# A change to a kernel

A Trainium2 kernel in raw Bass. Each change is traced through the code before it is run; then its result is given, and at the end why.

## The inputs

From the reference program:

~~~python
D_MODEL = 1024
BATCH = 1
SEQ = 512
DEPTH = 2
GRID_W = 64
CTX_LEN = 256
HEAD_DIM = 64
A_HEADS = 8
A_KV_HEADS = 2
A_GROUP = A_HEADS // A_KV_HEADS
A_BLOCK = 128
ROPE_THETA = 10000.0
B_HEADS = 8
NA_ROWS = 8
NA_COLS = 16
C_GROUPS = 4
C_GROUP_W = 128
BRANCH_W = 512
N_BRANCH = 3
D_FF = -(-8 * D_MODEL // (3 * 256)) * 256
IN_SIZES = (A_HEADS * HEAD_DIM, A_KV_HEADS * HEAD_DIM, A_KV_HEADS * HEAD_DIM,
            B_HEADS * HEAD_DIM, B_HEADS * HEAD_DIM, B_HEADS * HEAD_DIM,
            C_GROUPS * C_GROUP_W, N_BRANCH * D_MODEL)
IN_SPLITS = tuple(sum(IN_SIZES[:i + 1]) for i in range(len(IN_SIZES) - 1))
D_IN = sum(IN_SIZES)
DEEPNORM_ALPHA = (2.0 * DEPTH) ** 0.25
DEEPNORM_BETA = (8.0 * DEPTH) ** -0.25
LN_EPS = 1e-6
RMS_EPS = 1e-6
kernel_name = 'hybrid_gqa_natten_fnet_dit_block'
_drawn_inputs = setup_inputs
def setup_inputs(seed: int = 0) -> dict:
    key = jax.random.key(seed)
    ks = jax.random.split(key, 18)
    def nrm(k, shape, s):
        return jax.random.normal(k, shape, jnp.float32) * s
    D = D_MODEL
    return {
        'x': nrm(ks[0], (BATCH, SEQ, D), 1.0),
        'c': nrm(ks[1], (BATCH, D), 1.0),
        'ctx': nrm(ks[2], (BATCH, CTX_LEN, D), 1.0),
        'c_ctx': nrm(ks[3], (D,), 1.0),
        'w_ada': nrm(ks[4], (DEPTH, D, 6 * D), 0.5 * D ** -0.5),
        'b_ada': nrm(ks[5], (DEPTH, 6 * D), 0.02),
        'w_in': nrm(ks[6], (DEPTH, D, D_IN), D ** -0.5),
        'q_norm': 1.0 + nrm(ks[7], (DEPTH, HEAD_DIM), 0.02),
        'k_norm': 1.0 + nrm(ks[8], (DEPTH, HEAD_DIM), 0.02),
        'rpb': nrm(ks[9], (DEPTH, B_HEADS, 2 * NA_ROWS - 1, 2 * NA_COLS - 1), 0.2),
        'w_branch': nrm(ks[10], (DEPTH, N_BRANCH, BRANCH_W, D), BRANCH_W ** -0.5),
        'w_out': nrm(ks[11], (DEPTH, D, D), D ** -0.5 * DEEPNORM_BETA),
        'ln1_g': 1.0 + nrm(ks[12], (DEPTH, D), 0.02),
        'ln1_b': nrm(ks[13], (DEPTH, D), 0.02),
        'w_gu': nrm(ks[14], (DEPTH, D, 2 * D_FF), D ** -0.5),
        'w_down': nrm(ks[15], (DEPTH, D_FF, D), D_FF ** -0.5 * DEEPNORM_BETA),
        'ln2_g': 1.0 + nrm(ks[16], (DEPTH, D), 0.02),
        'ln2_b': nrm(ks[17], (DEPTH, D), 0.02),
    }
def setup_inputs(seed=0):
    import zlib
    import numpy as np
    out = dict(_drawn_inputs(seed))
    spreads = {}
    factors = {'ctx': 7.433,
     'c_ctx': 3.058,
     'b_ada': 5.739,
     'q_norm': 27.648,
     'k_norm': 26.454,
     'rpb': 24.152}
    for name, (base, spread) in spreads.items():
        noise = np.random.default_rng([zlib.crc32(name.encode()), seed]).standard_normal(out[name].shape)
        drawn = base * np.exp(spread * noise) if base else spread * noise
        out[name] = __import__('jax').numpy.asarray(drawn.astype(out[name].dtype))
    for name, factor in factors.items():
        out[name] = (out[name] * factor).astype(out[name].dtype)
    return out
~~~

## The kernel

This version passes the check below. Parts that the changes do not touch are left out, as marked.

~~~python
import concourse.bass as bass
from concourse import mybir
import math
import numpy as np
F32 = mybir.dt.float32
F32R = mybir.dt.float32r
I32 = mybir.dt.int32
ALU = mybir.AluOpType
ACT = mybir.ActivationFunctionType
AX = mybir.AxisListType
DEPTH = 2
D = 1024
LAT, CTX = 512, 256
P = 128
KD = D // P
LT, CT = LAT // P, CTX // P
ALLT = LT + CT
TOK = LAT + CTX
HALF = TOK // 2
HD = 64
HEADS = 8
KV_A = 2
GRID_W, ROWS, WIN = 64, 8, 16
# ... lines 24 to 30 left out
LEAD = 4
ALPHA = (2.0 * DEPTH) ** 0.25
EPS = 1e-6
QSCALE = HD ** -0.5
MASKED = -1e30
# ... lines 36 to 40 left out
ADA_UNITS = 6 * D // P
# ... lines 42 to 44 left out
FILL_STEPS = 3 * KD
BIAS_HALF = BIAS_W // 2
SCORES_AT = ((0, 1024), (0, 768))
# ... lines 48 to 54 stand in the diff
PRIME = 8
ADA_WINDOWS = {("fourier_in", 0): (18, 42), ("values", 0): (42, 48)}
ADA_BESIDE = {("gate_up", 0): (48, 4), ("down", 0): (60, 4), ("gate_up", 1): (72, 3), ("down", 1): (81, 4),
              ("gate_up", 2): (93, 1)}
ADA_PER_PAIR = 6
ADA_FIRST = 18
# ... lines 61 to 67 stand in the diff
class Phase:
    def __init__(self, kind, layer, tiles, unit, units, part=None):
        self.kind, self.layer, self.tiles, self.unit, self.units, self.part = kind, layer, tiles, unit, units, part
        self.width = tiles * P
        self.first, self.chunks = 0, 0
        self.groups = ()
        self.at = {}
def plan():
    phases, unit = [], 0
    def add(kind, layer, tiles, units=0, part=None):
# ... lines 78 to 83 left out
    def add_part(name, layer, part, lead=0):
        first, chunks = PARTS[part]
# ... lines 86 to 110 left out
    for ph in phases:
        ph.at = dict(counts)
# ... lines 113 to 119 left out
def stays(ph, g, i):
    return ph.kind == "bridge" and i >= len(ph.groups[g]) - 2
# ... lines 122 to 126 left out
    return (ph.layer, 0, 0) if ph.kind == "modulate" else (ph.layer, 1, 3) if ph.part == 0 else (ph.layer + 1, 0, 0)
def ends(ph):
    return ph.layer == DEPTH - 1 and ph.part == 1
# ... lines 130 to 143 stand in the diff
            odd = sum(len(tiles) // 2 for tiles in ph.groups)
            got.update({"normed": t - odd, "normed_odd": odd, "turned": n * KD, "h_val": n * KD,
                        "h_hi": n * KD // 2, "h_hi_odd": n * KD // 2, "h_lo": n * KD})
        if ph.part == 0:
            lead = n * LEAD
            got.update({"projected": n * KD, "silu": lead, "hidden": lead, "hidden_hi": lead, "hidden_lo": lead})
        else:
            got["summed"] = n * KD
            if not last:
                got["evacuated"] = KB
# ... lines 154 to 179 left out
def build(nc, x_in, ctx_in, cond, cond_cols, w_first, w_ada, b_ada, stream, qk_gain, norm_rows, bias, ident_in,
          rope_in, dft_ch, dft_lat, dft_ctx, scratch, cond_scratch, out):
    phases, n_units = plan()
    base = (nc.sbuf_base + 63) // 64 * 64
    end = nc.sbuf_top
# ... lines 185 to 196 left out
    h_hi = sb("h_hi", [P, KD, TOK], F32R)
    h_lo = sb("h_lo", [P, KD, TOK], F32R)
# ... lines 199 to 205 left out
    neg_mean = sb("neg_mean", [P, 2, ALLT])
    square_s = sb("square_s", [P, 2, ALLT])
    NH_A = HEADS + KV_A
    var_s = sb("var_s", [P, ALLT * NH_A])
    std_s = sb("std_s", [P, ALLT * NH_A])
    inv_s = sb("inv_s", [P, ALLT * NH_A])
    tmp_s = sb("tmp_s", [P, ALLT * NH_A])
    shift_s = sb("shift_s", [P, ALLT])
# ... lines 214 to 220 left out
    R = cursor[0]
# ... lines 222 to 262 left out
    silu_g = sb("silu_g", [P, 2, TOK], at=R)
# ... lines 264 to 271 left out
    ps = nc.alloc_psum_tensor("ps", [P, 8, 512], F32)
# ... lines 273 to 291 left out
    def S(name):
        if name not in sems:
            sems[name] = nc.alloc_semaphore(name)
        return sems[name]
# ... lines 296 to 299 left out
    def after(ph, n=1):
# ... lines 301 to 303 left out
    def at(ph, name):
        return ph.at.get(name, 0) + (PRIME if name in PRIMED else 0)
# ... lines 306 to 315 left out
    with block:
# ... lines 317 to 450 left out
        def _(act):
# ... lines 452 to 457 left out
            nc.scalar.activation(cond_rows[:, :], cond_rows[:, :], ACT.Silu).then_inc(S("cond_ready"), 1)
# ... lines 459 to 478 left out
            def row_tile(ph, g, i, second):
                t = ph.groups[g][i]
                return span(ROWS_BANK[i % 2], D) if not second and stays(ph, g, i) else xr[:, t, :]
            def squares(ph, g, second, some=slice(None)):
                tiles, of = ph.groups[g], xn_first if ph.kind == "first_norm" else xn
                base = (2 - ends(ph)) * len(ph.groups[0]) * g + second * len(tiles) * (ph.kind == "bridge")
                for i, t in list(enumerate(tiles))[some]:
                    act.wait_ge(S("mean_ready"), at(ph, "mean_ready") + base + i + 1)
                    if second and ph.kind == "bridge":
                        act.wait_ge(S("shifted"), at(ph, "shifted") + len(ph.groups[0]) * g + i + 1)
                    nc.scalar.activation(of[:, slot_of(ph, g, i), :], row_tile(ph, g, i, second), ACT.Square, bias=neg_mean[:, second, t:t + 1],
# ... lines 490 to 499 stand in the diff
            def store(ph, g):
                for i, t in enumerate(ph.groups[g]):
                    act.wait_ge(S("shifted"), at(ph, "shifted") + len(ph.groups[0]) * g + i + 1)
                    dst = out[t, :, :] if ends(ph) else scratch[2 * ph.layer + ph.part + 1, t, :, :]
                    act.dma_start(dst, xr[:, t, :]).then_inc(S("stored"), 16)
            def modulated(ph, g, k):
                layer, part, m = modulated_into(ph)
                a, b = columns_of(ph.groups[g])
                if k == 0:
                    act.wait_ge(S("mods_ready"), MODS_READY[layer, part])
                act.wait_ge(S("turned"), at(ph, "turned") + KD * g + k + 1)
                for x, y, c in by_condition(a, b):
                    some = turned_columns(ph, k, x - a, y - a)
                    last = nc.scalar.activation(some, some, ACT.Identity,
                                                scale=mods_v[:, layer, m + 1, k, c:c + 1],
                                                bias=mods_v[:, layer, m, k, c:c + 1])
                last.then_inc(S("h_val"), 1)
                if k % 2:
                    act.wait_ge(S("h_val"), at(ph, "h_val") + KD * g + k + 1)
                    nc.scalar.activation(h_hi[:, k, a:b], turned_columns(ph, k, 0, b - a), ACT.Copy).then_inc(S("h_hi_odd"), 1)
            def rows_of_input(t):
                return x_in[t * P:(t + 1) * P, :] if t < LT else ctx_in[(t - LT) * P:(t - LT + 1) * P, :]
            def first_norm(ph):
                for t in range(ALLT):
                    if t == ALLT // 2:
                        act.wait_ge(S("first_used"), 1)
                    act.dma_start(xr[:, t, :], rows_of_input(t)).then_inc(S("loaded"), 16)
# ... lines 527 to 555 left out
            def tokens_a(ph):
                bridge = after(ph, -1) if ph.layer else None
                banks, u = token_banks(ph), ph.unit
# ... lines 559 to 588 left out
            def query_parts(ph, c):
                w = ph.width
                for x in range(2):
                    rows = slice(HD * x, HD * x + HD)
                    last = nc.scalar.activation(halves(q_st[1][c][x][rows, 0:w], w), product(qk_bank(c, 0), w, rows), ACT.Copy,
                                                scale=QSCALE)
# ... lines 595 to 779 left out
            def bridge(ph):
                lead = ph.part == 0
                def projected(g, k):
                    a, b = columns_of(ph.groups[g])
                    bank = (KD * g + k) % PRODUCT_BANKS
                    for x, y, c in by_condition(a, b):
                        last = nc.scalar.activation(acc[:, k, x:y], ps[:, bank, x - a:y - a], ACT.Copy,
                                                    scale=mods_v[:, ph.layer, 2, k, c:c + 1])
                    last.then_inc(S("projected"), 1)
                def produced(g, k):
                    u = ph.unit + KD * g + k
                    act.wait_ge(S("unit_done"), u + 1)
                    if u + 2 < n_units:
                        split(u + 2, k % 2)
                    if lead:
                        projected(g, k)
                def gated(g, c):
# ... lines 797 to 803 stand in the diff
                        unit_done(u, n % 2, (lambda: gated(g, n // 2)) if n % 2 == 0 else None)
                        return
# ... lines 806 to 811 stand in the diff
                for k in range(KD):
                    produced(0, k)
                if lead:
# ... lines 815 to 855 stand in the diff
                    for n in range(KB):
                        consumed(0, n)
                        if n == 0:
                            squares(ph, 1, 0)
                        elif n == 2:
                            squares(ph, 1, 1)
                    applied(ph, 1)
                    store(ph, 1)
                if ends(ph):
                    act.wait_ge(S("stored"), at(ph, "stored") + 16 * ph.tiles)
            def gate_up(ph):
                with act.Fori(0, ph.chunks // 2) as i:
                    for c in range(2):
                        def use():
                            act.wait_ge(S("hidden"), at(ph, "hidden") + 2 * i + c - 1)
                            nc.scalar.activation(halves(silu_g[:, c, 0:ph.width], ph.width), product(chunk_bank(ph, c), ph.width), ACT.Silu
                                                 ).then_inc(S("silu"), 1)
# ... lines 873 to 883 left out
        def _(dve):
            prime(dve, ("branch_read", "merged", "hidden", "summed", "added", "ada_used"))
            def ada_three(kind, n):
                for s in range(ADA_SLOTS):
                    dve.wait_ge(ada_ready[s], 16 * (n - ADA_FIRST // ADA_SLOTS) + 16)
                    u = ADA_SLOTS * n + s
                    for c, done in enumerate(("ada_half", "ada_used")):
# ... lines 891 to 894 left out
                        nc.vector.scalar_tensor_tensor(
                            ada_unused[kind][:, :], ada_raw[kind][:, s, :], 1.0, ada_cond[kind][:, c, :],
                            ALU.mult, ALU.mult, accum_out=mods[:, bass.ds(u, 1), c]).then_inc(S(done), 1)
# ... lines 898 to 901 left out
            def ada_window(kind, layer):
                first, end = ADA_WINDOWS[kind, layer]
                n = list(ADA_WINDOWS).index((kind, layer)) + 1
                dve.wait_ge(S("cond_loaded"), 32 + 16 * n)
                with dve.Fori(first // ADA_SLOTS, end // ADA_SLOTS) as i:
                    ada_three(kind, i)
                dve.wait_ge(S("ada_used"), PRIME - ADA_FIRST + end)
                ada_biased(first, end, mods[:, first:end, :])
# ... lines 910 to 954 stand in the diff
                def tile_mean(i):
                    dve.wait_ge(S("added"), at(ph, "added") + base + i + 1)
                    mean(ph, 0, tiles[i])
                for i, t in enumerate(tiles):
                    dve.wait_ge(S("rows_turned"), at(ph, "rows_turned") + base + i + 1)
                    rows = span(ROWS_BANK[i % 2], D)
                    nc.vector.scalar_tensor_tensor(rows if stays(ph, g, i) else xr[:, t, :], xr[:, t, :], ALPHA, rows, ALU.mult, ALU.add,
                                                   accum_out=sum_s[:, 0, t:t + 1]).then_inc(S("added"), 1)
# ... lines 963 to 974 stand in the diff
                def shift(i):
                    t = tiles[i]
                    dve.wait_ge(S("scaled"), at(ph, "scaled") + base + i + 1)
                    scaled = span(ROWS_BANK[i % 2], D) if stays(ph, g, i) else xn[:, slot_of(ph, g, i), :]
                    nc.vector.scalar_tensor_tensor(xr[:, t, :], scaled, inv_s[:, t:t + 1],
                                                   ln_rows[:, 1, :], ALU.mult, ALU.add,
                                                   accum_out=sum_s[:, 1, t:t + 1]).then_inc(S("shifted"), 1)
                def tile_mean(i):
# ... lines 983 to 1001 stand in the diff
                    t = tiles[i]
                    nc.vector.tensor_scalar(of[:, slot_of(ph, g, i), :], xr[:, t, :], inv_s[:, ALLT + t:ALLT + t + 1],
                                            shift_s[:, t:t + 1], ALU.mult, ALU.add).then_inc(S("normed_odd"), 1)
            def parts_of_h(ph, g):
                a, b = columns_of(ph.groups[g])
                def low(k):
                    nc.vector.tensor_tensor(h_lo[:, k, a:b], turned_columns(ph, k, 0, b - a), h_hi[:, k, a:b].bitcast(F32), ALU.subtract
                                            ).then_inc(S("h_lo"), 1)
                for k in range(0, KD, 2):
                    n = (KD * g + k) // 2 + 1
                    dve.wait_ge(S("h_val"), at(ph, "h_val") + KD * g + k + 1)
                    nc.vector.tensor_copy(h_hi[:, k, a:b], turned_columns(ph, k, 0, b - a)).then_inc(S("h_hi"), 1)
                    dve.wait_ge(S("h_hi"), at(ph, "h_hi") + n)
# ... lines 1015 to 1017 left out
            def first_norm(ph):
                dve.wait_ge(S("loaded"), 16 * ALLT)
                for t in range(ALLT):
                    nc.vector.tensor_reduce(sum_s[:, 1, t:t + 1], xr[:, t, :], axis=AX.X, op=ALU.add
                                            ).then_inc(S("summed_x"), 1)
# ... lines 1023 to 1029 stand in the diff
                for s in (1, 4):
                    nc.vector.tensor_scalar(bias_v[:, :, s, :], bias_v[:, :, s, :], 1.0, None, ALU.add
                                            ).then_inc(S("bias_raised"), 1)
                dve.wait_ge(S("bias_raised"), 2)
# ... lines 1034 to 1041 left out
            def tokens_a(ph):
# ... lines 1043 to 1045 left out
                step = chain("rope_step", at(ph, "rope_step"))
# ... lines 1047 to 1064 left out
            def rotate(ph):
                step = chain("rope_step", at(ph, "rope_step") - ROTATE_STEPS)
# ... lines 1067 to 1073 left out
                for t in range(ALLT):
# ... lines 1075 to 1082 left out
                    for a, b, g in parts:
                        for quarter in range(2):
                            def of(v, q):
                                return v.rearrange("p h (a q d) -> p h a q d", a=2, q=2)[:, :, :, q, :]
# ... lines 1087 to 1281 left out
            def chunk_of_hidden(ph, n, c, count, a, b, bank, wide):
                w = b - a
                hi = hid_hi[:, bass.ds(n, 1), a:b].rearrange("p a b -> p (a b)")
                lo = hid_lo[:, bass.ds(n, 1), a:b].rearrange("p a b -> p (a b)")
                up = product(bank, w) if wide else ps[:, bank, 0:w]
                def shaped(x):
                    return halves(x, w) if wide else x
                dve.wait_ge(S("silu"), at(ph, "silu") + count + 1)
                nc.vector.tensor_tensor(up, shaped(silu_g[:, c, 0:w]), up, ALU.mult).then_inc(S("hidden"), 1)
                dve.wait_ge(S("hidden"), at(ph, "hidden") + count + 1)
                nc.vector.tensor_copy(shaped(hi), up).then_inc(S("hidden_hi"), 1)
                dve.wait_ge(S("hidden_hi"), at(ph, "hidden_hi") + count + 1)
                nc.vector.tensor_tensor(shaped(lo), up, shaped(hi.bitcast(F32)), ALU.subtract).then_inc(S("hidden_lo"), 1)
# ... lines 1295 to 1301 left out
            def bridge(ph):
                lead = ph.part == 0
                def produced(g, k):
                    a, b = columns_of(ph.groups[g])
                    bank = (KD * g + k) % PRODUCT_BANKS
                    dve.wait_ge(S("unit_done"), ph.unit + KD * g + k + 1)
                    summed(ph, k, [(acc[:, k, x:y], ps[:, bank, x - a:y - a], mods_v[:, ph.layer, 5, k, c:c + 1])
                                   for x, y, c in by_condition(a, b)])
# ... lines 1310 to 1327 stand in the diff
                    consumed(0, 3)
                    for c in range(LEAD):
                        consumed(1, c)
                    return
                for k in range(KD):
# ... lines 1333 to 1354 stand in the diff
                beside = ada_beside(ph)
                if beside and beside[0] == ADA_UNITS:
                    dve.wait_ge(S("cond_loaded"), 32 + 16 * (len(ADA_WINDOWS) + 1))
                def pair(i, ada):
                    for c in range(2):
                        n = 2 * i + c
                        if ada and ph.first:
                            ada_three("gate_up", beside[0] // ADA_SLOTS + n)
                        elif ada and c:
# ... lines 1364 to 1366 left out
                loaded = beside[1] // (2 if ph.first else 1) if beside else 0
                for i in range(loaded):
                    pair(i, True)
                if (ph.kind, ph.part) == list(ADA_BESIDE)[-1] and beside:
                    end = DEPTH * ADA_UNITS
                    dve.wait_ge(S("ada_used"), PRIME + end - ADA_FIRST)
# ... lines 1373 to 1377 left out
            def down(ph):
                beside, w = ada_beside(ph), ph.width
# ... lines 1380 to 1393 left out
            for ph in phases:
                if (ph.kind, ph.layer) in ADA_WINDOWS and ph.kind != "values":
                    ada_window(ph.kind, ph.layer)
                work = {"first_norm": first_norm, "modulate": modulate, "tokens_a": tokens_a, "values": values,
# ... lines 1398 to 1403 left out
        def _(pe):
# ... lines 1405 to 1438 left out
            def group_columns(u, s, bank, x_hi, x_lo, k_tiles, a, b, ready=lambda k: None, between=lambda k: None):
                for k in range(k_tiles):
                    weights_ready(u, k * P)
                    ready(k)
                    for name in TERMS:
                        w, x = term(name, s, x_hi, x_lo)
                        last = nc.tensor.matmul(ps[:, bank, 0:b - a], w[:, s, k * P:(k + 1) * P], x[:, k, a:b],
                                                start=k == 0 and name == TERMS[0], stop=k == k_tiles - 1 and name == TERMS[-1])
                    between(k)
                return last
# ... lines 1449 to 1461 left out
            def h_ready(ph, g):
                def ready(k):
                    pe.wait_ge(S("h_lo"), at(ph, "h_lo") + KD * g + k + 1)
                return ready
            def turn_columns(ph, g):
                def between(k):
# ... lines 1468 to 1478 left out
            def turn_rows(ph, g):
                chunks, base = ("projected", "summed")[ph.part], len(ph.groups[0]) * g
# ... lines 1481 to 1490 left out
            def fourier_in(ph):
                pe.wait_ge(S("h_lo"), at(ph, "h_lo") - 3)
                ready = h_ready(after(ph, -1), 0)
                for j in range(KB):
                    columns(ph, ph.unit + j, j % 2, fixed(2 * j, True), h_hi, h_lo, KD, ready=ready).then_inc(S("unit_done"), 1)
            def token_rows(u, s, tiles, cols, banks, kk_first, per, free, between=lambda k: None):
                for kk in range(per):
                    k = kk_first + kk
                    weights_ready(u, kk * cols)
                    for t in range(tiles):
# ... lines 1501 to 1508 left out
                        between(kk * tiles + t)
                last.then_inc(S("unit_done"), 1)
            def tokens_a(ph):
                banks, u, first = token_banks(ph), ph.unit, 0
                for units, tiles, cols in ((4, ph.tiles, 512), (2, ALLT, 256)):
                    def free(t):
                        n = first + t
                        if banks[n] in banks[:n]:
                            held = max(m for m in range(n) if banks[m] == banks[n])
# ... lines 1518 to 1523 stand in the diff
                    if ph.layer and cols == 256:
                        for k in range(KD):
                            h_ready(after(ph, -1), 1)(k)
                    for j in range(units):
                        between = turn_columns(after(ph, -1), 1) if ph.layer and cols == 512 and j == 1 else lambda k: None
                        token_rows(u + j, j % 2, tiles, cols, banks[first:], j * per, per, free, between)
                    u += units
                    first += tiles
            def values(ph):
                pe.wait_ge(S("branch_read"), at(ph, "branch_read") - 3)
                columns(ph, ph.unit, 0, fixed(qk_bank(0, 1), True), h_hi, h_lo, KD, width=TOK).then_inc(S("unit_done"), 1)
                pe.wait_ge(S("branch_read"), at(ph, "branch_read") - 2)
                columns(ph, ph.unit + 1, 1, fixed(qk_bank(0, 0), ph.width > LAT), h_hi, h_lo, KD).then_inc(S("unit_done"), 1)
# ... lines 1537 to 1583 left out
            def o_ready(ph):
                def ready(k):
# ... lines 1586 to 1592 left out
            def merge_a(ph):
                for c in range(KD):
# ... lines 1595 to 1599 left out
                    last = columns(ph, u, u % 2, fixed(bank, ph.width > LAT), o_sb[:, :, 0, :], o_sb[:, :, 1, :], KB, first=KB * (c % 2),
                                   ready=o_ready(ph))
# ... lines 1602 to 1766 left out
            def bridge(ph):
                lead = ph.part == 0
                made = ("projected", "summed")[ph.part]
                x_hi, x_lo, k_tiles = (y_hi, y_lo, KD) if lead else (hid_hi, hid_lo, PARTS[-1][1])
                def ready(k):
# ... lines 1772 to 1774 left out
                        pe.wait_ge(S("hidden_lo"), at(ph, "hidden_lo") - k_tiles + k + 1)
                def produced(g, n, between=lambda k: None):
                    a, b = columns_of(ph.groups[g])
                    m = KD * g + n
                    if m >= PRODUCT_BANKS:
                        pe.wait_ge(S(made), at(ph, made) + m - PRODUCT_BANKS + 1)
                    group_columns(ph.unit + m, n % 2, m % PRODUCT_BANKS, x_hi, x_lo, k_tiles, a, b, ready, between
                                  ).then_inc(S("unit_done"), 1)
# ... lines 1783 to 1790 left out
                if ends(ph):
                    pe.wait_ge(S("shifted"), at(ph, "shifted") + len(ph.groups[0]))
# ... lines 1793 to 1795 left out
                if not lead:
                    for n in range(KB):
                        m = 2 * KD + n
                        if n < PRODUCT_BANKS:
                            pe.wait_ge(S("summed"), at(ph, "summed") + m - PRODUCT_BANKS + 1)
                        else:
                            pe.wait_ge(S("evacuated"), at(ph, "evacuated") + n - PRODUCT_BANKS + 1)
                        group_columns(first + n, n % 2, m % PRODUCT_BANKS, h_hi, h_lo, KD, 0, LAT,
                                      h_ready(ph, 0) if n == 0 else lambda k: None).then_inc(S("unit_done"), 1)
                        if n == 0:
                            turn_rows(ph, 1)
                    return
                for g, tiles in enumerate(ph.groups):
# ... lines 1809 to 1828 stand in the diff
                pe.wait_ge(S("summed"), at(ph, "summed") - 1)
                with pe.Fori(0, ph.chunks // 2) as i:
                    for c in range(2):
                        u, bank, wide = ph.unit + 4 * i + 2 * c, chunk_bank(ph, c), ph.width > LAT
                        pe.wait_ge(S("silu"), at(ph, "silu") + 2 * i + c - 1)
                        if c and ph.first:
                            pe.wait_ge(S("hidden_lo"), at(ph, "hidden_lo"))
                        columns(ph, u, 0, fixed(bank, wide), h_hi, h_lo, KD).then_inc(S("unit_done"), 1)
                        pe.wait_ge(S("summed"), at(ph, "summed"))
                        pe.wait_ge(S("hidden_lo"), at(ph, "hidden_lo") + 2 * i + c - 1)
                        columns(ph, u + 1, 1, fixed(bank + 2, wide), h_hi, h_lo, KD).then_inc(S("unit_done"), 1)
            def down(ph):
                chunks = PARTS[ph.part][1]
                def ready(k):
                    pe.wait_ge(S("hidden_lo"), at(ph, "hidden_lo") - chunks + k + 1)
                with pe.Fori(0, KD // 2) as i:
                    for s in range(2):
                        pe.wait_ge(S("summed"), at(ph, "summed") + 2 * i + s - 1)
                        columns(ph, ph.unit + 2 * i + s, s, fixed(2 * s, ph.width > LAT), hid_hi, hid_lo, chunks,
                                ready=ready).then_inc(S("unit_done"), 1)
            for ph in phases:
                work = {"first_norm": first_norm, "modulate": modulate, "fourier_in": fourier_in, "tokens_a": tokens_a,
                        "fourier": fourier, "merge_c": merge_c, "merge_a": merge_a, "merge_b": merge_b, "values": values,
                        "attention": attention, "bridge": bridge, "gate_up": gate_up, "down": down}.get(ph.kind)
                if work:
                    work(ph)
TOKEN_BANKS = ((0, 1, 2, 3, 4, 5, 6, 7), (2, 0, 1, 3, 4, 5, 6, 7))
MODS_READY = {(0, 0): 1, (0, 1): 2, (1, 0): 4, (1, 1): 4}
def token_banks(ph):
# ... lines 1858 to 1863 stand in the diff
    return TOKEN_BANKS[ph.layer][(n + ph.tiles + ALLT) % 8]
def latent_keys(branch, t):
    if t >= LT:
# ... lines 1867 to 1896 left out
    for c, first in ((1, 2 * pairs - 3), (2, 4 * pairs - 3), (3, 4 * pairs)):
# ... lines 1898 to 1920 left out
    tiles = [row * GRID_W + block * WIN + col for block in range(GRID_W // WIN)]
    for block in (2, 3):
        tiles[block] = np.where(col == 0, tiles[block], LAT - tiles[3 - block])
    return np.concatenate(tiles)
def context_order():
    first = np.arange(P)
# ... lines 1927 to 1963 left out
        for n, (first, count) in enumerate(PARTS):
# ... lines 1965 to 2042 left out
    got = np.empty((1, LAT, D), np.float32)
    got[0, latent_order()] = r.results[0]["out_x"].reshape(LAT, D)
    return got
~~~

## The check

Each version is built for the chip and then run in the instruction-level simulator with its race detector on. The run must end, and the outputs must be finite and agree with the reference within bounds. A version can fail by a data race, a semaphore race, a deadlock, NaN or inf, wrong values, a read of memory that it has not written, or a refusal by the build. The simulator fills memory that was never written with NaN and refuses most reads of bytes that still belong to an earlier tile. The race detector takes semaphore waits and drains, with what follows from them, as order. Queue order serves between TensorE's matmuls and transposes, except in the row-tile case below; on another engine it does not order a compute instruction's write after an earlier compute instruction's read, whatever the distance. It also counts as data races, when nothing orders them, two engines on one PSUM bank and 32-partition quadrant, reads included; two matmuls from different row tiles of one tiling mode into one bank and quadrant; and two Pool instructions in which different Q7 cores both read or both write the same 16 partitions, the cores being counted from each operand's start partition. A wait on an engine's compute instruction covers its earlier compute instructions. Most reads of SBUF or PSUM bytes last written under another tensor's name are refused, padding included.

## Change 1, to the kernel above

~~~diff
--- before.py
+++ after.py
@@ -48,7 +48,6 @@
 TURN_BANK, OUT_BANK, FILL_BANK = (4, 3), (6, 5), (7, 6)
 TURNED_BANK, ROWS_BANK = (4, 5, 6, 7), (4, 6)
 PRODUCT_BANKS = 3
-LEAD_BANKS = ((3, 1), (2, 0))
 MERGE_BANKS = (2, 0, 4, 6)
 VALUE_BANKS = (4, 5, 6, 7, 2, 3)
 VALUE_ORDER = (2, 3, 4, 5, 0, 1)
@@ -61,7 +60,8 @@
 GROUPS = {(0, 0): ((0, 1, 2), (3, 4, 5)), (0, 1): ((0, 1, 2, 3), (4, 5)),
           (1, 0): ((0, 1), (2, 3)), (1, 1): ((0, 1), (2, 3))}
 ALL_TILES = (tuple(range(ALLT)),)
-FIRST_ROOT, SECOND_ROOT = 9, 10
+FIRST_ROOT, SECOND_ROOT = 14, 16
+ROOT_BANK = 3
 ROTATE_STEPS = 11 + 3 * ALLT
 ROPE_STEPS = ROTATE_STEPS + 3 + 2 * ALLT
 ROOT_SEED = float(0x5F3759DF)
@@ -130,14 +130,14 @@
 def increments(ph):
     t, k = ph.tiles, ph.kind
     if k == "first_norm":
-        return {"loaded": 16 * t, "summed_x": t, "mean_ready": t, "squared": t, "norm_step": SECOND_ROOT * t, "root_ready": t,
+        return {"loaded": 16 * t, "summed_x": t, "mean_ready": t, "squared": t, "norm_step": 12, "root_ready": 1,
                 "normed": t // 2, "normed_odd": t // 2}
     if k == "modulate":
         return {"turned": KD, "h_val": KD, "h_hi": KD // 2, "h_hi_odd": KD // 2, "h_lo": KD}
     if k == "bridge":
         last, n = ends(ph), len(ph.groups)
         got = {"rows_turned": t, "added": t, "mean_ready": (2 - last) * t, "squared": (2 - last) * t,
-               "norm_step": t * (FIRST_ROOT + SECOND_ROOT * (not last)), "root_ready": t * (2 - last),
+               "norm_step": n * (FIRST_ROOT + SECOND_ROOT * (not last)), "root_ready": n * (2 - last),
                "scaled": t, "shifted": t, "stored": 16 * t, "rows_loaded": 32,
                "x_loaded0": 16 * len(ph.groups[0]), "x_loaded1": 16 * len(ph.groups[1])}
         if not last:
@@ -490,10 +490,9 @@
                                          accum_out=square_s[:, second, t:t + 1]).then_inc(S("squared"), 1)
             def applied(ph, g):
                 tiles, of = ph.groups[g], xn_first if ph.kind == "first_norm" else xn
-                ready = at(ph, "root_ready") + (2 * len(ph.groups[0]) * g + len(tiles) if ph.kind == "bridge" else 0)
+                act.wait_ge(S("root_ready"), at(ph, "root_ready") + (2 * g + 2 if ph.kind == "bridge" else 1))
                 for i in range(0, len(tiles), 2):
                     t = tiles[i]
-                    act.wait_ge(S("root_ready"), ready + i + 1)
                     nc.scalar.activation(of[:, slot_of(ph, g, i), :], xr[:, t, :], ACT.Identity,
                                          scale=inv_s[:, ALLT + t:ALLT + t + 1],
                                          bias=shift_s[:, t:t + 1]).then_inc(S("normed"), 1)
@@ -797,7 +796,7 @@
                     w = P * len(ph.groups[g])
                     n = LEAD * g + c
                     act.wait_ge(S("hidden"), at(ph, "hidden") + n - 1)
-                    nc.scalar.activation(silu_g[:, c % 2, 0:w], ps[:, LEAD_BANKS[c % 2][0], 0:w], ACT.Silu).then_inc(S("silu"), 1)
+                    nc.scalar.activation(silu_g[:, c % 2, 0:w], ps[:, lead_bank(g, 2 * c), 0:w], ACT.Silu).then_inc(S("silu"), 1)
                 def consumed(g, n):
                     u = ph.unit + 2 * KD + 2 * LEAD * g + n
                     if lead:
@@ -806,6 +805,22 @@
                     def use():
                         nc.scalar.activation(u_cols[:, n, 0:LAT], ps[:, (2 * KD + n) % PRODUCT_BANKS, :], ACT.Copy).then_inc(S("evacuated"), 1)
                     unit_done(u, n % 2, use)
+                def norm_work(g, n):
+                    tiles = len(ph.groups[g])
+                    if n == 0:
+                        squares(ph, g, 0)
+                    elif n == 2 and tiles > 2:
+                        squares(ph, g, 1, slice(0, 1))
+                    elif n == 3:
+                        squares(ph, g, 1, slice(1, tiles) if tiles > 2 else slice(0, 1 if g and lead else tiles))
+                    elif n == 4 and tiles == 2 and g and lead:
+                        squares(ph, g, 1, slice(1, 2))
+                    elif n == 5:
+                        applied(ph, g)
+                    elif n == 6:
+                        store(ph, g)
+                        for j in range(KD):
+                            modulated(ph, g, j)
                 if lead:
                     act.wait_ge(S("merged"), at(ph, "merged"))
                     act.wait_ge(S("mods_ready"), MODS_READY[ph.layer, 1])
@@ -815,41 +830,20 @@
                     load_table(ACT.Silu)
                 for k in range(KD):
                     produced(1, k)
-                    if k == 0:
-                        squares(ph, 0, 0)
-                    elif ends(ph):
-                        if k == KD - 3:
+                    if ends(ph):
+                        if k == 0:
+                            squares(ph, 0, 0)
+                        elif k == KD - 3:
                             store(ph, 0)
-                    elif k == 2 and len(ph.groups[0]) > 2:
-                        squares(ph, 0, 1, slice(0, 1))
-                    elif k == 3:
-                        squares(ph, 0, 1, slice(len(ph.groups[0]) > 2, None))
-                    elif k == 4:
-                        applied(ph, 0)
-                    elif k == 5:
-                        store(ph, 0)
-                    elif k == KD - 2:
-                        for j in range(KD):
-                            modulated(ph, 0, j)
+                    else:
+                        norm_work(0, k)
                 if ends(ph):
                     squares(ph, 1, 0)
                     store(ph, 1)
                 elif lead:
                     for n in range(2 * LEAD):
                         consumed(0, n)
-                        if n == 0:
-                            squares(ph, 1, 0)
-                        elif n == 2 and len(ph.groups[1]) > 2:
-                            squares(ph, 1, 1, slice(0, 1))
-                        elif n == 3:
-                            squares(ph, 1, 1, slice(len(ph.groups[1]) > 2, None))
-                        elif n == 4:
-                            applied(ph, 1)
-                        elif n == 5:
-                            store(ph, 1)
-                        elif n == 6:
-                            for j in range(KD):
-                                modulated(ph, 1, j)
+                        norm_work(1, n)
                     for n in range(2 * LEAD):
                         consumed(1, n)
                 else:
@@ -910,45 +904,36 @@
                 dve.wait_ge(S("mods_ready"), n + 1)
             def chain(name, start):
                 count = [start]
-                def step(instruction):
-                    count[0] += 1
-                    instruction.then_inc(S(name), 1)
+                def step(*instructions):
+                    for instruction in instructions:
+                        count[0] += 1
+                        instruction.then_inc(S(name), 1)
                     dve.wait_ge(S(name), count[0])
                 return step
             def mean(ph, second, t):
                 nc.vector.tensor_scalar(neg_mean[:, second, t:t + 1], sum_s[:, second, t:t + 1], -1.0 / D, None,
                                         ALU.mult).then_inc(S("mean_ready"), 1)
-            def inverse_root(ph, g, second, i):
+            def roots(ph, g, second):
                 tiles, last = ph.groups[g], ends(ph)
-                n, t, before = len(tiles), tiles[i], len(ph.groups[0]) * g
-                if ph.kind == "bridge":
-                    count = (2 - last) * before + n * second + i
-                    steps = (FIRST_ROOT + SECOND_ROOT * (not last)) * before
-                    steps += FIRST_ROOT * n + SECOND_ROOT * i if second else FIRST_ROOT * i
-                else:
-                    count, steps = i, SECOND_ROOT * i
-                step = chain("norm_step", at(ph, "norm_step") + steps)
+                n, t = len(tiles), tiles[0]
+                step = chain("norm_step", at(ph, "norm_step") + (FIRST_ROOT + SECOND_ROOT * (not last)) * g + FIRST_ROOT * second)
                 a = ALLT * second + t
-                var, root, tmp, inv = (x[:, a:a + 1] for x in (var_s, std_s, tmp_s, inv_s))
-                total = square_s[:, second, t:t + 1]
-                dve.wait_ge(S("squared"), at(ph, "squared") + count + 1)
-                step(nc.vector.tensor_scalar(var, total, D * EPS, None, ALU.add))
-                step(nc.vector.tensor_scalar(tmp.bitcast(I32), var.bitcast(I32), 1, None, ALU.logical_shift_right))
-                step(nc.vector.tensor_scalar(root.bitcast(I32), tmp.bitcast(I32), -1.0, ROOT_SEED, ALU.mult, ALU.add))
-                scale = 1.0
+                tmp, root = tmp_s[:, a:a + n], inv_s[:, a:a + n]
+                var_p, tmp_p, root_p = (ps[:, ROOT_BANK, 8 * x:8 * x + n] for x in range(3))
+                dve.wait_ge(S("squared"), at(ph, "squared") + (2 - last) * len(ph.groups[0]) * g + n * second + n)
+                step(nc.vector.tensor_scalar(var_p, square_s[:, second, t:t + n], 1.0 / D, EPS, ALU.mult, ALU.add))
+                step(nc.vector.tensor_scalar(tmp_p.bitcast(I32), var_p.bitcast(I32), 1, None, ALU.logical_shift_right))
+                step(*(nc.vector.tensor_scalar(x.bitcast(I32), tmp_p.bitcast(I32), -1.0, ROOT_SEED, ALU.mult, ALU.add) for x in (root, root_p)))
                 for turn in range(3):
-                    step(nc.vector.tensor_scalar(tmp, root, root, var, ALU.mult, ALU.mult))
-                    step(nc.vector.tensor_scalar(root, tmp, -3.0 * scale * scale, root, ALU.add, ALU.mult))
-                    scale = -2.0 * scale ** 3
-                got = nc.vector.tensor_scalar(inv, root, math.sqrt(D) / scale, None, ALU.mult)
+                    step(nc.vector.scalar_tensor_tensor(tmp, root, -0.5, root_p, ALU.mult, ALU.mult))
+                    step(nc.vector.tensor_tensor(tmp, tmp, var_p, ALU.mult))
+                    got = nc.vector.scalar_tensor_tensor(root, tmp, 1.5, root_p, ALU.add, ALU.mult)
+                    if turn < 2 or second:
+                        step(got, nc.vector.scalar_tensor_tensor(root_p, tmp, 1.5, root_p, ALU.add, ALU.mult))
                 if second:
-                    step(got)
-                    got = nc.vector.tensor_scalar(shift_s[:, t:t + 1], neg_mean[:, 1, t:t + 1], inv, None, ALU.mult)
+                    got = nc.vector.tensor_tensor(shift_s[:, t:t + n], neg_mean[:, 1, t:t + n], root_p, ALU.mult)
                 got.then_inc(S("root_ready"), 1)
-                dve.wait_ge(S("root_ready"), at(ph, "root_ready") + count + 1)
-            def second_roots(ph, g):
-                for i in range(len(ph.groups[g])):
-                    inverse_root(ph, g, 1, i)
+                dve.wait_ge(S("root_ready"), at(ph, "root_ready") + (2 - last) * g + second + 1)
             def added(ph, g):
                 tiles, base = ph.groups[g], len(ph.groups[0]) * g
                 dve.wait_ge(S(f"x_loaded{g}"), at(ph, f"x_loaded{g}") + 16 * len(tiles))
@@ -963,12 +948,17 @@
                     if i:
                         tile_mean(i - 1)
                 tile_mean(len(tiles) - 1)
-            def affine(ph, g, between=()):
+            def affine(ph, g, works={}):
                 tiles, base = ph.groups[g], len(ph.groups[0]) * g
+                n = len(tiles)
                 dve.wait_ge(S("rows_loaded"), at(ph, "rows_loaded") + 32)
+                def then(point):
+                    for work in works.get(point, ()):
+                        work()
                 def scale(i):
                     t = tiles[i]
                     rows, kept = span(ROWS_BANK[i % 2], D), stays(ph, g, i)
+                    dve.wait_ge(S("squared"), at(ph, "squared") + (2 - ends(ph)) * base + i + 1)
                     nc.vector.scalar_tensor_tensor(rows if kept else xn[:, slot_of(ph, g, i), :], rows if kept else xr[:, t, :],
                                                    neg_mean[:, 0, t:t + 1], ln_rows[:, 0, :], ALU.add, ALU.mult
                                                    ).then_inc(S("scaled"), 1)
@@ -983,19 +973,21 @@
                     dve.wait_ge(S("shifted"), at(ph, "shifted") + base + i + 1)
                     if not ends(ph):
                         mean(ph, 1, tiles[i])
-                inverse_root(ph, g, 0, 0)
-                scale(0)
-                for i in range(1, len(tiles)):
-                    inverse_root(ph, g, 0, i)
+                for i in range(n - 1):
                     scale(i)
-                    shift(i - 1)
+                    then(("scaled", i))
+                roots(ph, g, 0)
+                then("rooted")
+                shift(0)
+                scale(n - 1)
+                tile_mean(0)
+                then(("shifted", 0))
+                for i in range(1, n):
+                    shift(i)
                     if i > 1:
-                        tile_mean(i - 2)
-                    for work in between[i - 1:i]:
-                        work()
-                shift(len(tiles) - 1)
-                for i in range(max(0, len(tiles) - 2), len(tiles)):
-                    tile_mean(i)
+                        tile_mean(i - 1)
+                    then(("shifted", i))
+                tile_mean(n - 1)
             def applied(ph, g):
                 tiles, of = ph.groups[g], xn_first if ph.kind == "first_norm" else xn
                 for i in range(1, len(tiles), 2):
@@ -1023,7 +1015,18 @@
                 for t in range(ALLT):
                     dve.wait_ge(S("summed_x"), at(ph, "summed_x") + t + 1)
                     mean(ph, 1, t)
-                second_roots(ph, 0)
+                step = chain("norm_step", at(ph, "norm_step"))
+                var, tmp, inv = (x[:, ALLT:2 * ALLT] for x in (var_s, tmp_s, inv_s))
+                dve.wait_ge(S("squared"), at(ph, "squared") + ALLT)
+                step(nc.vector.tensor_scalar(var, square_s[:, 1, :], 1.0 / D, EPS, ALU.mult, ALU.add))
+                step(nc.vector.tensor_scalar(tmp.bitcast(I32), var.bitcast(I32), 1, None, ALU.logical_shift_right))
+                step(nc.vector.tensor_scalar(inv.bitcast(I32), tmp.bitcast(I32), -1.0, ROOT_SEED, ALU.mult, ALU.add))
+                for turn in range(3):
+                    step(nc.vector.scalar_tensor_tensor(tmp, inv, -0.5, inv, ALU.mult, ALU.mult))
+                    step(nc.vector.tensor_tensor(tmp, tmp, var, ALU.mult))
+                    step(nc.vector.scalar_tensor_tensor(inv, tmp, 1.5, inv, ALU.add, ALU.mult))
+                nc.vector.tensor_tensor(shift_s[:, :], neg_mean[:, 1, :], inv, ALU.mult).then_inc(S("root_ready"), 1)
+                dve.wait_ge(S("root_ready"), at(ph, "root_ready") + 1)
                 applied(ph, 0)
                 dve.wait_ge(S("consts"), 16 * 4)
                 bias_v = ada_bias[:, :].rearrange("p (l s k) -> p l s k", l=DEPTH, s=6)
@@ -1310,18 +1313,19 @@
                 def consumed(g, c):
                     a, b = columns_of(ph.groups[g])
                     dve.wait_ge(S("unit_done"), ph.unit + 2 * KD + 2 * LEAD * g + 2 * c + 2)
-                    chunk_of_hidden(ph, c, c % 2, LEAD * g + c, a, b, LEAD_BANKS[c % 2][1], False)
+                    chunk_of_hidden(ph, c, c % 2, LEAD * g + c, a, b, lead_bank(g, 2 * c + 1), False)
+                def works(of, g, points):
+                    return {point: [lambda k=k: of(g, k) for k in some] for point, some in points.items()}
                 if lead:
                     added(ph, 0)
                     affine(ph, 0)
-                    second_roots(ph, 0)
+                    roots(ph, 0, 1)
                     applied(ph, 0)
                     parts_of_h(ph, 0)
                     added(ph, 1)
-                    consumed(0, 0)
-                    affine(ph, 1)
+                    affine(ph, 1, works(consumed, 0, {"rooted": (0,)}))
                     consumed(0, 1)
-                    second_roots(ph, 1)
+                    roots(ph, 1, 1)
                     applied(ph, 1)
                     consumed(0, 2)
                     parts_of_h(ph, 1)
@@ -1333,22 +1337,20 @@
                     produced(0, k)
                 produced(1, 0)
                 added(ph, 0)
-                produced(1, 1)
-                beside = len(ph.groups[0]) - 1
-                affine(ph, 0, [lambda k=k: produced(1, k) for k in range(2, 2 + beside)])
-                for k in range(2 + beside, KD - 2):
-                    produced(1, k)
+                if len(ph.groups[0]) > 2:
+                    affine(ph, 0, works(produced, 1, {("scaled", 0): (1,), ("scaled", 2): (2,), "rooted": (3, 4), ("shifted", 0): (5,),
+                                                      ("shifted", 2): (6,)}))
+                else:
+                    affine(ph, 0, works(produced, 1, {"rooted": (1, 2), ("shifted", 0): (3,), ("shifted", 1): (4, 5, 6)}))
                 if not ends(ph):
-                    second_roots(ph, 0)
+                    roots(ph, 0, 1)
                     applied(ph, 0)
-                produced(1, KD - 2)
-                if not ends(ph):
                     parts_of_h(ph, 0)
                 produced(1, KD - 1)
                 added(ph, 1)
                 affine(ph, 1)
                 if not ends(ph):
-                    second_roots(ph, 1)
+                    roots(ph, 1, 1)
                     applied(ph, 1)
             def gate_up(ph):
                 w = ph.width
@@ -1518,6 +1520,8 @@
                             pe.wait_ge(S("evacuated"), at(ph, "evacuated") + held + 1)
                         elif not ph.layer:
                             pe.wait_ge(S("evacuated"), at(ph, "evacuated") - KB + banks[n] // 2 + 1)
+                        elif banks[n] == ROOT_BANK:
+                            pe.wait_ge(S("root_ready"), at(ph, "root_ready"))
                         elif n < PRODUCT_BANKS:
                             pe.wait_ge(S("evacuated"), at(ph, "evacuated") - KB + n + 2)
                     per = UNIT * P // cols
@@ -1809,20 +1813,19 @@
                     a, b = columns_of(tiles)
                     for c in range(LEAD):
                         u, n = first + 2 * LEAD * g + 2 * c, LEAD * g + c
-                        gate_bank, up_bank = LEAD_BANKS[c % 2]
-                        if n == 1:
-                            pe.wait_ge(S("projected"), at(ph, "projected") + 2 * KD - 1)
-                        elif n > 1:
-                            pe.wait_ge(S("silu"), at(ph, "silu") + n - 1)
-                        group_columns(u, 0, gate_bank, h_hi, h_lo, KD, a, b, h_ready(ph, g) if c == 0 else lambda k: None
+                        if n < 2:
+                            pe.wait_ge(S("projected"), at(ph, "projected") + 2 * KD - 2 + 2 * n)
+                        else:
+                            pe.wait_ge(S("hidden_lo"), at(ph, "hidden_lo") + n - 1)
+                        group_columns(u, 0, lead_bank(g, 2 * c), h_hi, h_lo, KD, a, b, h_ready(ph, g) if c == 0 else lambda k: None
                                       ).then_inc(S("unit_done"), 1)
                         if n == 0:
                             turn_rows(ph, 1)
-                        if n < 2:
-                            pe.wait_ge(S("projected"), at(ph, "projected") + 2 * KD - 2 * (n == 0))
+                        if n == 0:
+                            pe.wait_ge(S("projected"), at(ph, "projected") + 2 * KD - 1)
                         else:
-                            pe.wait_ge(S("hidden_lo"), at(ph, "hidden_lo") + n - 1)
-                        group_columns(u + 1, 1, up_bank, h_hi, h_lo, KD, a, b,
+                            pe.wait_ge(S("silu"), at(ph, "silu") + n)
+                        group_columns(u + 1, 1, lead_bank(g, 2 * c + 1), h_hi, h_lo, KD, a, b,
                                       between=turn_columns(ph, 1) if g == 0 and c == LEAD - 1 else lambda k: None
                                       ).then_inc(S("unit_done"), 1)
             def gate_up(ph):
@@ -1858,6 +1861,8 @@
     return [TOKEN_BANKS[ph.layer][n % 8] for n in range(ph.tiles + ALLT)]
 def chunk_bank(ph, c):
     return 4 * ((c + (ph.first > 0)) % 2)
+def lead_bank(g, n):
+    return (2 * KD + 2 * LEAD * g + n) % PRODUCT_BANKS
 def qk_bank(c, key):
     return (0, 2)[key] if c == 0 else 6
 def z_bank(ph, n):
~~~

### Trace

1. Hunks in order.
- `LEAD_BANKS` goes.
- `FIRST_ROOT, SECOND_ROOT = 14, 16` and `ROOT_BANK = 3` arrive.
- `increments`: `norm_step` and `root_ready` now count per group.
- ACT `applied`: one wait on `root_ready` per group.
- ACT `gated`: bank becomes `lead_bank(g, 2 * c)`.
- ACT `norm_work`: new schedule of squares, applied, store and modulated.
- DVE `chain`: `step` takes several instructions and waits once.
- DVE `roots`: whole group at once, operands in SBUF (`tmp_s`, `inv_s`) and in PSUM bank 3 at columns 0, 8, 16.
- DVE `affine`: work points, with `scale` waiting on `squared`.
- DVE `first_norm`: batched root in SBUF.
- DVE `bridge`: `consumed` and `produced` moved to the work points.
- PE `tokens_a`: a wait for bank 3. PE lead bridge: banks 0 to 2 with new waits. `lead_bank` added.

2. Do the step counts agree with the constants? `roots` with `second=0`: var 1, tmp 2, the pair root and root_p 4. Turns 0 and 1 add 1+1+2 each, giving 12, and turn 2 adds 2, giving 14. Its `got` goes to `root_ready`. With `second=1` turn 2 adds the pair too, giving 16. `first_norm`: 3 + 9 = 12. All agree. `root_ready` gets one per call, so 2 per group, or 1 where the bridge ends; `applied` waits for `2 * g + 2`, which is the second root of group g.

3. Are the PSUM operands legal? The Trainium skill page on PSUM allows at most one PSUM tensor input per VectorE instruction. `scalar_tensor_tensor(tmp, root, -0.5, root_p, ...)` has `root` in `inv_s` and only `root_p` in PSUM. `tensor_tensor(tmp, tmp, var_p, ...)` has one, and so has the product into `shift_s`. Writes to PSUM are F32 or its I32 view, 4 bytes wide. With n up to 4, the slots at 0, 8 and 16 do not overlap. Legal.

4. Does another engine meet bank 3 during the roots? In the bridge, products use banks 0 to 2, and `ROWS_BANK` with D = 1024 covers 4-5 and 6-7. `lead_bank` gives values below 3. The merge before it may fill banks 2-3, but ACT waits on `merged` before its squares, and the roots wait on `squared`. Layer-1 `tokens_a` reaches bank 3 at n = 3 and there waits `S("root_ready"), at(ph, "root_ready")`, the whole preceding bridge. That closes the bank question.

5. Are the instructions inside one `step` independent? The seed pair writes `inv_s` and `root_p`, both from `tmp_p`, so neither touches what the other writes. The turn pair is different:
`got = nc.vector.scalar_tensor_tensor(root, tmp, 1.5, root_p, ALU.add, ALU.mult)`
`step(got, nc.vector.scalar_tensor_tensor(root_p, tmp, 1.5, root_p, ALU.add, ALU.mult))`.
Python evaluates the arguments first, so both instructions are issued before `step` adds its increments, and `dve.wait_ge` follows only after both.

6. Trip by hand: bridge (0, 0), group 0 is (0, 1, 2), n = 3, second = 0, start value s. After the seed pair the wait is s+4. Turn 0: tmp, wait s+5; tmp times var, wait s+6. Then `got` reads bank 3, columns 16 to 18, and writes `inv_s[:, 0:3]`. The next instruction writes bank 3, columns 16 to 18. Nothing stands between them; the wait for s+8 comes after both. This is a write after a read of the same bytes on VectorE, and the check's rule is that queue order there does not order it, whatever the distance. The same pair recurs in turn 1 (s+9 to s+12), and in turn 2 as well when `second` is 1. Other reuses of `root_p` are covered: the read in the first product of a turn is waited for by its own `step`. The suspicion stays open, because no line closes it.

7. Is the new `affine` order safe for the row tiles? For the tiles that stay, `scale(i)` writes in place over rows that ACT's first square reads, and it now waits on `squared` for tile i. `shift(i)` waits on `scaled`. `scale(n - 1)` sits after `shift(0)`, and indices still ascend. With n = 3: scale 0, scale 1, roots, shift 0, scale 2, shift 1, shift 2. Nothing is lost there.

8. Can the work points block? Take bridge (0, 1), group 0 of four tiles. DVE: shift 0, scale 3, mean 0, `produced(1, 5)`, shift 1, shift 2, mean 1, then `("shifted", 2): (6,)`, and only then shift 3. `produced(1, 6)` waits for the unit with k = 6 of group 1. ACT's `produced` issues `split(u + 2, k % 2)`, so that unit's split comes at ACT k = 4. At k = 3 ACT runs `squares(ph, g, 1, slice(1, tiles))`, which needs the second mean of tile 2 and `shifted` for tile 3, both after DVE's `produced(1, 6)`. If the PE needs the split before unit 6, ACT, PE and DVE wait in a ring. Before the change DVE asked only up to k = 4 before shift 3, whose split comes at k = 2. The bodies of `split` and `weights_ready` are left out, so the ring rests on what their names and the `u + 2` distance show.

9. Does the two-tile form block too? It runs `(4, 5, 6)` before `tile_mean(1)`, but the only non-lead bridge with a two-tile group 0 is (1, 1), which `ends`. There ACT has no second squares, so no such ring forms.

10. Lead-bridge banks. PE n = 0 writes gate bank 16 % 3 = 1 after `projected` + 14 and up bank 2 after + 15. n = 1 gives gate 0 after + 16 and up 1 after `silu` + 1, and bank 1 was the gate read by silu 0. n = 2 gives gate 2 after `hidden_lo` + 1 and up 0 after `silu` + 2. n = 4 starts g = 1: index 24 gives gate 0 after `hidden_lo` + 3, where chunk 3's gate was 1 and up 2, and chunk 2's up was 0. These close.

11. `first_norm`'s batched root works in `var_s`, `tmp_s` and `inv_s`, one instruction per `step`, so it has no unwaited pair. `shift_s` is then written once, and `root_ready` is waited on before `applied`.

12. Weighing. Two faults were found. The unordered overwrite of `root_p` is met in turn 0 of the first lead bridge's first root, on every schedule. The ring at `produced(1, 6)` lies later, in the second bridge of layer 0, and depends partly on unprinted bodies. The forecast is a data race on `root_p` in bank 3.

Verdict before the run: it fails with a data race (chance of passing: 4 in 100).

### Result

The version deadlocked.

~~~text
DeadlockException: Deadlock detected!
simulate(): machine quiescent with 29 timeline(s) still parked — deadlock:
  core 0 I-18819: parked on SemWait { wait: SyncWait { sync_type: semaphore, id: 113, ant_name: Some("lo_made"), wait_mode: sem_ge_imm, wait_value: Some(313), wait_reg: None }, receive_overhead_ns: 12 }
  core 0 I-2510: parked on SemWait { wait: SyncWait { sync_type: semaphore, id: 125, ant_name: Some("hi_made"), wait_mode: sem_ge_imm, wait_value: Some(313), wait_reg: None }, receive_overhead_ns: 35 }
  core 0 I-5284: parked on SemWait { wait: SyncWait { sync_type: semaphore, id: 136, ant_name: Some("mean_ready"), wait_mode: sem_ge_imm, wait_value: Some(25), wait_reg: None }, receive_overhead_ns: 4 }
[cut]
~~~

## Trying a fix

Step 8 found this ring. I-5284 waits for `mean_ready` 25: 6 + 12 from earlier phases, then 4 + 2 + 1, the second mean of tile 2. I-18819 and I-2510, at 313 for `lo_made` and `hi_made`, likely want the unheld split. The message is cut. `produced(1, 6)` must follow all second means.

~~~diff
--- before.py
+++ after.py
@@ -930,5 +930,6 @@
                     got = nc.vector.scalar_tensor_tensor(root, tmp, 1.5, root_p, ALU.add, ALU.mult)
                     if turn < 2 or second:
-                        step(got, nc.vector.scalar_tensor_tensor(root_p, tmp, 1.5, root_p, ALU.add, ALU.mult))
+                        step(got)
+                        step(nc.vector.scalar_tensor_tensor(root_p, tmp, 1.5, root_p, ALU.add, ALU.mult))
                 if second:
                     got = nc.vector.tensor_tensor(shift_s[:, t:t + n], neg_mean[:, 1, t:t + n], root_p, ALU.mult)
@@ -1339,6 +1340,6 @@
                 added(ph, 0)
                 if len(ph.groups[0]) > 2:
-                    affine(ph, 0, works(produced, 1, {("scaled", 0): (1,), ("scaled", 2): (2,), "rooted": (3, 4), ("shifted", 0): (5,),
-                                                      ("shifted", 2): (6,)}))
+                    affine(ph, 0, works(produced, 1, {("scaled", 0): (1,), ("scaled", 2): (2,), "rooted": (3, 4), ("shifted", 0): (5,)}))
+                    produced(1, KD - 2)
                 else:
                     affine(ph, 0, works(produced, 1, {"rooted": (1, 2), ("shifted", 0): (3,), ("shifted", 1): (4, 5, 6)}))
~~~

With all four second means issued first, ACT can leave its squares at k = 3 and reach the split at k = 4, while `summed` keeps its order. The second edit closes step 6's overwrite of `root_p`, which the deadlock may have hidden; the increments stay 14 and 16. The two-tile form needs no move, by step 9. Left-out bodies and later phases, never reached so far, remain the risk; a pass is likelier than not. Chance of passing: 77 in 100.

The patched version passed the check.

The run carried both edits; it confirms the move of `produced(1, KD - 2)`, since the other edit only adds a wait on DVE's own work and cannot break a ring. It was not run on a chip. "must follow all second means" holds only while ACT takes tiles 1 to 3 at k = 3; moving those squares behind ACT's split at k = 4 should also break the ring. Blaming `lo_made` and `hi_made` guessed at left-out lines. The ring is cured, but product 6's place beside the last shift is lost. Splitting the `root_p` pair adds a wait that no run showed necessary, though by the check's printed rule queue order on VectorE does not cover that write after a read.

## Why change 1 failed

The rule comes from the code: each engine's stream is in order, so streams whose waits form a ring stop for good. Before the change `range(2, 2 + beside)`, with `beside` 3, put products 2 to 4 inside `affine` and left 5 and 6 behind it, so the last split wanted there was made before ACT's k = 3 squares. The semaphores are real, so a chip would hang too (not run).

The trace in hindsight. Step 8 traced the ring correctly; step 12 then ranked it second behind a race. The false move is in step 12: it made step 6's open suspicion of the `root_p` pair the forecast, as a fault met first and on every schedule. Bridge (0, 0) had run its roots, with the pair unsplit, before the deadlock in bridge (0, 1), and the result names a deadlock. The patched version splits the pair, so its pass does not show that the pair was a fault, and nothing printed shows why no race was reported.

Step 12 also set the ring aside as partly dependent on unprinted bodies. That dependence was real: the PE's wait for a split stands in left-out lines. The printed lines were still enough to rank it high: `u + 2` in ACT's `produced`, ACT's squares at k = 3, and DVE's loop order `shift(i)`, `tile_mean(i - 1)`, `then(("shifted", i))`. The counts in steps 2, 9 and 10 hold.

To carry over. When work moves to another point of an engine's stream, write for each wait which loop trip of the other engine releases it, and what that engine waits for before it; here product unit u needs the split that ACT issues in its trip for unit u - 2, so no ACT wait before that split may depend on DVE work queued behind the product.
